# A change to a kernel

A Trainium2 kernel in raw Bass. Each change is traced through the code before it is run; then its result is given, and at the end why.

## The inputs

From the reference program:

~~~python
D_MODEL = 1024
BATCH = 1
SEQ = 2048
DEPTH = 1
DEC_BATCH = 8
DEC_SEQ = 4
PAST_LEN = 4096
PAGE_SIZE = 128
HEAD_DIM = 64
D_MIX = D_MODEL
D_CONV = (3 * D_MIX) // 8
N_MEM_HEADS = 4
D_MEMQ = N_MEM_HEADS * HEAD_DIM
D_SWA = D_MIX - D_CONV - D_MEMQ
N_SWA_HEADS = D_SWA // HEAD_DIM
N_SWA_KV = 2
SWA_GROUP = N_SWA_HEADS // N_SWA_KV
D_SWA_KV = N_SWA_KV * HEAD_DIM
N_MEM = 256
CONV_WIDTH = 3
WINDOW = 128
BLOCK = 128
RMS_EPS = 1e-6
NEG_INF = -1e30
SPLIT_SIZES = (D_CONV, D_CONV, D_CONV, D_CONV, D_SWA, D_SWA_KV, D_SWA_KV, D_SWA, D_MEMQ, D_MEMQ)
D_IN = sum(SPLIT_SIZES)
kernel_name = "hymba_conv_swa_sink_alibi_memxattn_step"
_drawn_inputs = setup_inputs
def setup_inputs(seed: int = 0) -> dict:
    key = jax.random.key(seed)
    ks = jax.random.split(key, 20)
    f32 = jnp.float32
    swa_buf = min(WINDOW, PAST_LEN)
    nrm = lambda k, shape, s=1.0: jax.random.normal(k, shape, f32) * s
    return {
        "x_prompt": nrm(ks[0], (BATCH, SEQ, D_MODEL)),
        "x_sample": nrm(ks[1], (DEC_BATCH, DEC_SEQ, D_MODEL)),
        "mem_prompt": nrm(ks[2], (BATCH, N_MEM, D_MODEL)),
        "state_conv": nrm(ks[3], (DEPTH, DEC_BATCH, CONV_WIDTH - 1, D_CONV)),
        "cache_swa_k": nrm(ks[4], (DEPTH, DEC_BATCH, swa_buf, N_SWA_KV, HEAD_DIM)),
        "cache_swa_v": nrm(ks[5], (DEPTH, DEC_BATCH, swa_buf, N_SWA_KV, HEAD_DIM)),
        "cache_mem_k": nrm(ks[6], (DEPTH, DEC_BATCH, N_MEM, N_MEM_HEADS, HEAD_DIM)),
        "cache_mem_v": nrm(ks[7], (DEPTH, DEC_BATCH, N_MEM, N_MEM_HEADS, HEAD_DIM)),
        "pre_norm_g": 1.0 + nrm(ks[8], (DEPTH, D_MODEL), 0.05),
        "post_norm_g": 1.0 + nrm(ks[9], (DEPTH, D_MODEL), 0.05),
        "w_in": nrm(ks[10], (DEPTH, D_MODEL, D_IN), D_MODEL ** -0.5),
        "conv_w": nrm(ks[11], (DEPTH, CONV_WIDTH, D_CONV), CONV_WIDTH ** -0.5),
        "attn_sinks": nrm(ks[12], (DEPTH, N_SWA_HEADS), 0.5),
        "mem_norm_g": 1.0 + nrm(ks[13], (DEPTH, D_MODEL), 0.05),
        "w_mem_k": nrm(ks[14], (DEPTH, D_MODEL, D_MEMQ), D_MODEL ** -0.5),
        "w_mem_v": nrm(ks[15], (DEPTH, D_MODEL, D_MEMQ), D_MODEL ** -0.5),
        "w_out": nrm(ks[16], (DEPTH, D_MIX, D_MODEL), D_MIX ** -0.5),
    }
def setup_inputs(seed=0):
    import zlib
    import numpy as np
    out = dict(_drawn_inputs(seed))
    spreads = {}
    factors = {'attn_sinks': 8.0}
    for name, (base, spread) in spreads.items():
        noise = np.random.default_rng([zlib.crc32(name.encode()), seed]).standard_normal(out[name].shape)
        drawn = base * np.exp(spread * noise) if base else spread * noise
        out[name] = __import__('jax').numpy.asarray(drawn.astype(out[name].dtype))
    for name, factor in factors.items():
        out[name] = (out[name] * factor).astype(out[name].dtype)
    return out
~~~

## The kernel

This version passes the check below. Parts that the changes do not touch are left out, as marked.

~~~python
from contextlib import ExitStack
import concourse.bass as bass
import numpy as np
from concourse import mybir
F32 = mybir.dt.float32
F32R = mybir.dt.float32r
ALU = mybir.AluOpType
ACT = mybir.ActivationFunctionType
AX = mybir.AxisListType
P = 128
D = 1024
KT = D // P
HD = 64
NQ = 4
TP = 512
NBLK = TP // P
NSEQ, ST = 8, 4
NS = NSEQ * ST
GS = 4
TG = GS * ST
NH, NKV, G = 6, 2, 3
MH = 4
NM = 256
W = 128
# ... lines 25 to 27 left out
SCALE = HD ** -0.5
# ... lines 29 to 166 left out
HALF_OF = [slice(0, HD), slice(HD, P)]
LAST_ROWS = [(b, slice(0, D)) for b in range(NBLK - 1)] + [(NBLK - 1, slice(h * FH, (h + 1) * FH)) for h in range(2)]
def layer(nc, x_prompt, x_sample, mem_rows, xt_d, xts_d, mt_d, weights, state_d, kt_d, cache_v, mkt_d, cache_mv, ck_old,
          cv_old, gains, post_g, post_gs, cw_d, sinks, sink_s_d, xs_q, quarters_d, ident_d, bias_d, seen_d, bias_s_d, y_prompt, y_sample, conv_p, k_p,
          v_p, mk_p, mv_p, conv_s, k_old, k_new, v_old, v_new):
    with ExitStack() as ctx:
# ... lines 173 to 186 left out
        y_hi, y_lo = sb("y_hi", [P, KT, TP], F32R), sb("y_lo", [P, KT, TP], F32R)
# ... lines 188 to 206 left out
        q_sb = sb("q_sb", [P, G, TP])
        mq_sb = sb("mq_sb", [P, 2, TP])
        k_sb = sb("k_sb", [P, W + TP])
        v_sb = sb("v_sb", [P, 1 + NBLK, NKV, HD])
# ... lines 211 to 218 left out
        pt = sb("pt", [P, NKV, 2, G, P])
# ... lines 220 to 229 left out
        gate = sb("gate", [P, 5, TP])
# ... lines 231 to 256 left out
        o_sum, mo_sum = sb("o_sum", [P, G, P]), sb("mo_sum", [P, 2 * P])
# ... lines 258 to 266 left out
        osel, mosel = sb("osel", [P, G, TG]), sb("mosel", [P, 2, TG])
        pj = [ctx.enter_context(nc.psum_tensor(f"pj{i}", [P, 512], F32)) for i in range(3)]
        pa = [ctx.enter_context(nc.psum_tensor(f"pa{i}", [P, 512], F32)) for i in range(5)]
# ... lines 270 to 284 left out
        sw_y32, sw_yhi, sw_y = sems("sw_y32 sw_yhi sw_y")
        mm_s, mm_max, mm_exp, mm_p, mm_turned, mm_pt, mm_pv = sems("mm_s mm_max mm_exp mm_p mm_turned mm_pt mm_pv")
        mm_y32, mm_yhi, mm_y = sems("mm_y32 mm_yhi mm_y")
# ... lines 288 to 336 left out
        def load_first(eng, i):
            ks = slice(4 * i * P, 4 * (i + 1) * P)
# ... lines 339 to 341 left out
        def _(sp):
# ... lines 343 to 380 left out
            for q in range(NQ):
                base, n_in = POS[q, "V0"], len(in_tiles(q))
                for t in range(4, n_in + 8 + 4):
# ... lines 384 to 386 left out
                    if t == 4 and q in (1, 2):
                        sp.wait_ge(proj_done, last_unit((q - 1, f"O1{KPS[-1]}")))
                        one = slice((q - 1) * GS, q * GS)
# ... lines 390 to 393 left out
                        for kt in range(2):
                            sp.dma_start(memv_c[:, kt], cache_mv[0, one, kt * P:(kt + 1) * P].rearrange(
# ... lines 396 to 456 left out
        def _(pool):
            step, need = chain(pool, pool_step)
            halves = [slice(a, a + D // 2) for a in range(0, D, D // 2)]
            quarters = [slice(a, a + D // 4) for a in range(0, D, D // 4)]
# ... lines 461 to 504 left out
            for b in range(NBLK):
                pool.wait_ge(o_means, NQ + b)
                one = slice(b, b + 1)
                pool.tensor_tensor(o_rstd[:, one], o_mean[:, one], neg_half[:, one], ALU.pow).then_inc(o_rstds, 1)
        @block.tensor
        def _(pe):
            def mm(out, lhsT, rhs, start, stop):
                return pe.matmul(out, lhsT, rhs, start=start, stop=stop)
            def spread_rstd(bank, a, n, ns, count):
                pe.wait_ge(diags, count)
                last = mm(pa[bank][:, 0:n], ones[:], diag[:, a:a + n], True, True)
                if ns:
                    last = mm(pa[bank][:, n:n + ns], ones[0:NS, :], diag[0:NS, TP:TH], True, True)
                last.then_inc(spread, 1)
            def terms(out, wh, wl, ah, al, first, last):
                mm(out, wh, ah, first, False)
                mm(out, wh, al, False, False)
                return mm(out, wl, ah, False, last)
            def sample_sums():
                pe.wait_ge(o_squares, 2 * NBLK * (SAMPLE_OUT + 1) + 2)
                pe.wait_ge(free_dve, FREE_DVE[SAMPLE_OUT, "O0", 2])
                mm(pa[2][:, 0:2], quarters_of[:], o_parts[:, NBLK, :], True, True).then_inc(s_sums, 1)
# ... lines 527 to 536 left out
            def sample_scores(q):
# ... lines 538 to 542 left out
                for s in range(GS):
                    mm(pa[3][32 * s:32 * s + 32, 0:P + TG], q_bd[:, g * GS + s, :], kt_s[:, s, :], True, True)
                for s in range(GS):
                    for p in range(2):
                        last = mm(pa[4][32 * s:32 * s + 32, 0:NM], mq_bd[:, g * GS + s, p, :], mkt_s[:, s, p, :],
                                  p == 0, p == 1)
                last.then_inc(ss_done, 1)
            def sample_turn(q):
# ... lines 551 to 553 left out
                for kt in range(2):
                    last = pe.transpose(pa[3][:, (2 + kt) * P:(3 + kt) * P], mprob_s[:, kt * P:(kt + 1) * P], ident[:])
                last.then_inc(sp_turned, 1)
            def sample_values(q):
                pe.wait_ge(spt_ready, q)
                for s in range(GS):
                    r = slice(32 * s, 32 * s + 32)
                    mm(pa[4][r, 0:P], pt_s[:, r], v_c[:, s, :], True, False)
                for s in range(GS):
                    r = slice(32 * s, 32 * s + 32)
                    mm(pa[4][r, 0:P], ptn_s[:, r], vn_t[q - 1][:], False, True)
                for kt in range(2):
                    for s in range(GS):
                        r = slice(32 * s, 32 * s + 32)
                        last = mm(pa[4][r, P:3 * P], mpt_s[:, kt, r], memv_c[:, kt, s, :], kt == 0, kt == 1)
# ... lines 569 to 572 left out
                    last = pe.transpose(pa[3][:, n * P:(n + 1) * P], o_s[:, n * P:(n + 1) * P], ident[:])
                last.then_inc(so_turned, 1)
            def swa_scores(q, i):
                if i == 0:
                    wait_used(pe, (q, "Q2", len(chunks(q)) - 1))
                    if q == SAMPLE_OUT + 1:
                        pe.wait_ge(s_mean, 1)
                    if q:
                        pe.wait_ge(free_dve, FREE_DVE[q - 1, "O1", out_blocks(q - 1) - 1])
                else:
                    pe.wait_ge(sw_y32, NBLK * q + i)
                for pair in range(0, NH, 2):
                    for e in range(2):
                        for h in SCORES[pair:pair + 2]:
                            r, place = HALF_OF[h // G], PLACE.index(h)
                            if h == 2 and e == 0:
                                pe.wait_ge(sw_s, NH * (NBLK * q + i) + 1)
                            a, own = (place % 2) * 2 * W + e * HD, i * P + e * HD
                            last = mm(pa[place // 2][HALF_OF[e], a:a + W + HD], q_sb[r, h % G, own:own + HD],
                                      k_sb[r, own:own + W + HD], True, True)
                            if e:
                                last.then_inc(sw_s, 1)
            def swa_turn(q, i):
                for a in range(3):
                    pe.wait_ge(sw_p, 3 * (NBLK * q + i) + a + 1)
                    for e in range(2):
                        last = pe.transpose(pa[a][:, e * P:(e + 1) * P], prob[:, 2 * a + e, 0:P], ident[:])
                    last.then_inc(sw_turned, 1)
            def swa_values(q, i):
# ... lines 602 to 611 stand in the diff
                wait_used(pe, (q, f"M{p}", len(chunks(q)) - 1))
                if i == 0 and q == 0:
                    pe.wait_ge(mv_ready, 2)
                elif i == 0:
                    pe.wait_ge(free_dve, FREE_DVE[q - 1, "O0", out_blocks(q - 1) - 1])
                    pe.wait_ge(h_ready, H_AT[q, 0, KT - 1])
                    pe.wait_ge(so_sel, min(q, 2))
                else:
                    pe.wait_ge(mm_y32, NBLK * q + i)
                for tb in range(2):
                    for e in range(2):
                        for hh in range(2):
                            at_q = gr * 2 * P + tb * P + e * HD
                            last = mm(pa[3 + hh][HALF_OF[e], tb * NM:(tb + 1) * NM], mq_sb[HALF_OF[hh], p, at_q:at_q + HD],
                                      mk_sb[HALF_OF[hh], p, :], True, True)
                last.then_inc(mm_s, 1)
            def mem_turn(q, i):
                for hh in range(2):
                    pe.wait_ge(mm_p, 2 * (NBLK * q + i) + hh + 1)
                    for kt in range(2):
                        for tb in range(2):
                            last = pe.transpose(pa[3 + hh][:, (2 * kt + tb) * P:(2 * kt + tb + 1) * P],
                                                mprob[:, 2 * hh + tb, kt * P:(kt + 1) * P], ident[:])
                    last.then_inc(mm_turned, 1)
            def mem_values(q, i):
                pe.wait_ge(mm_pt, 2 * (NBLK * q + i + 1))
                p = i % 2
                for kt in range(2):
                    for hh in range(2):
                        a = (2 * p + hh) * HD
                        last = mm(pa[3][HALF_OF[hh], 0:2 * P], mv_sb[:, kt, a:a + HD],
                                  mpt[:, hh, kt, :, :].rearrange("p a b -> p (a b)"), kt == 0, kt == 1)
                last.then_inc(mm_pv, 1)
# ... lines 645 to 679 left out
            def warm(n):
                for _ in range(n):
                    mm(pa[2][:, 0:P], ones[:], ones[:], True, True)
            def first_sums():
                pe.wait_ge(x_added, 1)
                for b in range(2):
                    last = mm(pa[4][:, b:b + 1], x_sq[:, 0, b * P:(b + 1) * P], ones[:, 0:1], True, True)
                last.then_inc(x_sums, 1)
            def project_mem(name, part):
# ... lines 689 to 703 left out
                else:
# ... lines 705 to 708 left out
                    rows = slice(b * P, (b + 1) * P)
                    for kk in (2 * (part % 2), 2 * (part % 2) + 1):
                        k = 4 * half + kk
                        out = pa[3 + b][:, 0:NM]
                        mm(out, m_hi[:, k, rows], wh[:, kk, :], k == 0, False)
                        mm(out, m_hi[:, k, rows], wl[:, kk, :], False, False)
                        last = mm(out, m_lo[:, k, rows], wh[:, kk, :], False, k == KT - 1)
# ... lines 716 to 721 left out
            def out_tile(q, half, kp, b):
# ... lines 723 to 737 left out
                if first and half == 0:
                    if b < 3:
                        pe.wait_ge(sw_y32, NBLK * (q + 1))
                    elif b == 3:
                        pe.wait_ge(mm_y32, NBLK * (q + 1))
# ... lines 743 to 750 left out
                for kk in range(2):
                    k = 2 * kp + kk
                    if b == NBLK:
                        raw = w_raw[n % RAW][:].rearrange("p (k f) -> p k f", k=2)
                        for g in range(4):
                            last = mm(out[g * NS:(g + 1) * NS, 0:P], y_s[:, k, :], raw[:, kk, g * P:(g + 1) * P],
                                      first and kk == 0, kp == KPS[-1] and kk == 1)
                        continue
                    yh, yl = y_hi[:, k, b * P:(b + 1) * P], y_lo[:, k, b * P:(b + 1) * P]
                    mm(out[:], yh, wh[:, kk, :], first and kk == 0, False)
                    mm(out[:], yh, wl[:, kk, :], False, False)
                    last = mm(out[:], yl, wh[:, kk, :], False, kp == KPS[-1] and kk == 1)
                last.then_inc(proj_done, 1)
            pe.wait_ge(ones_set, 1)
            for a in range(3):
                for c in range(4):
                    mm(pa[a][:, c * P:(c + 1) * P], ones[:], ones[:], True, True)
            warm(WARM)
            project_first(0)
            first_sums()
            project_first(1)
            spread_rstd(4, 256, 256, NS, 2)
            pe.wait_ge(ident_loaded, 16)
            for q in range(NQ):
                for t, name in enumerate(in_tiles(q)):
                    for part in range(4):
                        s = 4 * t + part
                        if name in MEM_TILES:
                            project_mem(name, part)
                        elif q or name not in FIRST:
                            per = 4 // len(chunks(q))
                            project(q, name, part // per, part % per)
                        if q == 0 and s == M_AT:
                            wait_used(pe, (0, "K0", 1))
                            spread_rstd(1, 0, NM, 0, 3)
                        if s == 0 and q == SAMPLE_OUT + 1:
                            sample_sums()
                        if q in (1, 2):
                            if s == SM_S:
                                sample_scores(q)
                            if s == SM_T:
                                sample_turn(q)
                            if s == SM_V:
                                sample_values(q)
                            if s == SM_O:
# ... lines 796 to 803 stand in the diff
                                if i == 0:
                                    nat_turn(q)
# ... lines 806 to 813 stand in the diff
                            for b in range(NBLK):
                                out_tile(q, half, kp, b)
                        for b in range(NBLK):
                            for kp in KPS[2:]:
                                out_tile(q, half, kp, b)
                        continue
                    for o, kp in enumerate(KPS):
                        for b in range(out_blocks(q)):
                            out_tile(q, half, kp, b)
        @block.scalar
        def _(act):
            def copy(out, in_, scale=1.0):
                return act.activation(out, in_, ACT.Copy, scale=scale)
            def first_square(b, rows=P):
                act.wait_ge(first_loaded[b], 16)
                act.activation(first_rows[0:rows, b, :], first_rows[0:rows, b, :], ACT.Square,
                               accum_out=ssq[0:rows, b:b + 1]).then_inc(squares, 1)
            def row_square(q, b):
                n = STAT[q, b]
                act.wait_ge(row_loaded, (n - 6) * 16)
                act.activation(x_row[:], x_row[:], ACT.Square, accum_out=ssq[:, n:n + 1]).then_inc(squares, 1)
            def h_hi_of(q, c, k):
                if q:
                    act.wait_ge(x_scaled, H_AT[q, c, k] - UNSCALED)
                elif k % 2 == 0:
                    act.wait_ge(xt_loaded[4 * c + k // 2], 16)
                if (q, c, k) == (0, 1, 0):
                    act.wait_ge(xts_loaded, 16)
                copy(piece(h_hi, q, c, k), x_piece(q, c, k), gain[:, 0, k:k + 1]).then_inc(h_his, 1)
            def m_hi_of(k):
                act.wait_ge(m_scaled, k + 1)
                copy(m_hi[:, k, :], m_t[:, k, :], gain[:, 1, k:k + 1]).then_inc(m_his, 1)
            def evac(q, name, c):
# ... lines 847 to 858 left out
                if name[:2] == "MK":
                    copy(mk_sb[:, int(name[2]), :], ps[:, 0:NM]).then_inc(free_act, 1)
                elif name == "K0":
                    act.wait_ge(carried, q)
                    copy(k_sb[:, W + a:W + a + n], ps[:, 0:n]).then_inc(free_act, 1)
                elif name[0] in "QM":
                    j = int(name[1])
                    copy((q_sb if name[0] == "Q" else mq_sb)[:, j, a:a + n], ps[:, 0:n], SCALE).then_inc(free_act, 1)
                elif name == "V0":
                    act.wait_ge(nat_turned, q)
                    copy(v_raw[:, a:a + n], ps[:, 0:n]).then_inc(free_act, 1)
# ... lines 870 to 876 left out
                elif name[:2] == "CC":
# ... lines 878 to 882 left out
                    copy(cc_t[:, a:a + n], ps[:, 0:n]).then_inc(free_act, 1)
            def memory_values():
                for kt in range(2):
                    act.wait_ge(proj_done, UNIT[0, "MV1", kt])
                    copy(mv_sb[:, kt, :], pa[3 + kt][:, 0:NM]).then_inc(mv_ready, 1)
            def values(q):
# ... lines 889 to 892 left out
                if q == 0:
                    for g in range(2):
                        copy(vn_t[g][:], pa[2][0:TG, (2 + g) * P:(3 + g) * P])
                for a in range(2):
                    last = copy(v_sb[:, 1 + 2 * a:3 + 2 * a, :, :].rearrange("p b v d -> p (b v d)"), pa[a][:, 2 * P:4 * P])
# ... lines 898 to 900 left out
                act.activation(prob_s[:], prob_s[:], ACT.Exp, bias=snmx[:], accum_out=ssum[:])
                act.activation(ssexp[:], sink_s[:], ACT.Exp, bias=snmx[:])
                act.activation(mprob_s[:], pa[4][:, 0:NM], ACT.Exp, bias=tnmx[:], accum_out=tsum[:]).then_inc(ss_exp, 1)
            def swa_exp(q, i):
                for a in range(3):
                    act.wait_ge(sw_max, 3 * (NBLK * q + i) + a + 1)
                    for h in (2 * a, 2 * a + 1):
                        last = act.activation(prob[:, h, 0:2 * W + 1], s_sb[:, h, 0:2 * W + 1], ACT.Exp,
                                              bias=nmx[:, h:h + 1], scale=-1.0, accum_out=den[:, h:h + 1])
                    last.then_inc(sw_exp, 1)
            def mem_exp(q, i):
                for hh in range(2):
                    act.wait_ge(mm_max, 2 * (NBLK * q + i) + hh + 1)
                    for u in (2 * hh, 2 * hh + 1):
                        last = act.activation(mprob[:, u, :], pa[3 + hh][:, (u % 2) * NM:(u % 2 + 1) * NM], ACT.Exp,
                                              bias=nmmx[:, u:u + 1], accum_out=msums[:, u:u + 1])
                    last.then_inc(mm_exp, 1)
            def mem_pt(q, i):
                for hh in range(2):
                    act.wait_ge(mm_turned, 2 * (NBLK * q + i) + hh + 1)
                    copy(mpt[:, hh, :, :, :].rearrange("p k t b -> p (k t b)"), pa[3 + hh][:]).then_inc(mm_pt, 1)
            def y_memory(q):
                act.wait_ge(nat_turned, q + 1)
                if q == 0:
                    act.wait_ge(mv_ready, 2)
                    act.wait_ge(v_stored, 16)
                if q in (1, 2):
                    act.wait_ge(so_sel, q)
                if q == NQ - 1:
# ... lines 930 to 942 stand in the diff
                a, n, ns = chunks(q)[c]
                act.wait_ge(cv_y32, CONV[q, j, c])
                last = copy(y_hi[:, j, a:a + n], g_t[:, a:a + n])
                if ns:
                    last = copy(y_s[:, j, :], g_t[:, TP:TH])
                last.then_inc(cv_yhi, 1)
            def out_square(q, half, b):
                bank = ((pa[b] if b < NBLK else pj[PJ[q, "O0", b]]) if half == 0 else
                        pj[PJ[q, "O1", b]] if b < 3 else pa[b - 3])
                act.wait_ge(proj_done, UNIT[q, f"O{half}{KPS[-1]}", b])
                n = FH if b < NBLK else P
                cols = slice(half * n, (half + 1) * n)
                junk = o_nat[:, b, cols] if b < NBLK else o_nat_s[:, cols]
                act.activation(junk, bank[:, 0:n], ACT.Square,
                               accum_out=o_parts[:, b, half:half + 1]).then_inc(o_squares, 1)
            def diag_of(group, first, n, sample=False):
                act.wait_ge(rstds, GROUP[group])
                a = SPAN[group][0]
                for b in range(n):
                    last = copy(diag[:, first + b * P:first + (b + 1) * P], ident[:], rstd[:, a + b:a + b + 1])
                if sample:
                    last = copy(diag[0:NS, TP:TH], ident[0:NS, 0:NS], rstd[0:NS, a + n:a + n + 1])
                last.then_inc(diags, 1)
            def keep(c):
                cols = slice(0, 2 * P) if c == 0 else slice(2 * P, TH)
                act.wait_ge(spread, 1 + c)
                copy(sp_r[:, cols], pa[3 + c][:, 0:cols.stop - cols.start])
                act.activation(sp_r2[:, cols], pa[3 + c][:, 0:cols.stop - cols.start], ACT.Square).then_inc(kept, 1)
            act.dma_start(gain[:], gains).then_inc(gain_loaded, 16)
# ... lines 972 to 981 left out
            copy(w_hi[1][:], w_raw[1][:]).then_inc(first_his, 1)
# ... lines 983 to 992 left out
                if b == 2:
                    keep(0)
            diag_of("b", 256, 2, True)
            keep(1)
            first_square(5)
            first_square(6)
            for q in range(NQ):
                for t, name in enumerate(in_tiles(q)):
                    for part in range(4):
                        s = 4 * t + part
                        per = 4 // len(chunks(q)) if name not in MEM_TILES else 4
                        if part % per == per - 1 and (q or name not in FIRST):
                            evac(q, name, part // per)
                            if name[:2] == "CB":
                                conv_hi(q, int(name[2]), part // per)
                        if q == 0 and s == M_AT - 4:
                            act.wait_ge(spread, 2)
                            diag_of("m", 0, 2)
                        if q + 1 < NQ and name == "CB1" and part == 1:
                            act.wait_ge(spread, 3 + q)
                            diag_of(q + 1, 0, NBLK)
                        if q == 0 and M_AT < s <= M_AT + 4:
                            for k in range(2 * (s - M_AT - 1), 2 * (s - M_AT)):
                                m_hi_of(k)
                        if q == 0 and name == "MV1" and part == 3:
                            memory_values()
                        if q in (1, 2) and s == SM_S:
                            sample_exp(q)
                        if q + 1 < NQ and part == 3 and t + 2 in STAT_TILES:
# ... lines 1022 to 1036 stand in the diff
                            for k in range(2 * (4 * half + o - 1), 2 * (4 * half + o)):
                                h_hi_of(q + 1, 0, k)
                    for b in range(out_blocks(q)):
                        out_square(q, half, b)
        @block.vector
        def _(dve):
            step, need = chain(dve, dve_step)
            def sub(out, whole, high):
                return dve.tensor_tensor(out, whole, high.bitcast(F32), ALU.subtract)
            def means_of(group):
                a, b = SPAN[group]
                dve.wait_ge(squares, b - N_FIRST)
                dve.tensor_scalar(mean[:, a:b], ssq[:, a:b], 1.0 / D, EPS, ALU.mult, ALU.add).then_inc(means, 1)
            def scale_x(q, c, k, bank):
                x = piece(x_t, q, c, k)
                if k == 0:
                    dve.wait_ge(spread, GROUP[q])
                if k % 2 == 0:
                    dve.wait_ge(xt_loaded[4 * c + k // 2], 16 * (q + 1))
                dve.tensor_tensor(x, x, pa[bank][:, 0:chunks(q)[c][1] + chunks(q)[c][2]], ALU.mult).then_inc(x_scaled, 1)
            def h_lo_of(q, c, k):
                dve.wait_ge(h_his, H_AT[q, c, k])
                dve.scalar_tensor_tensor(out=piece(h_lo, q, c, k), in0=x_piece(q, c, k), scalar=gain[:, 0, k:k + 1],
                                         in1=piece(h_hi, q, c, k).bitcast(F32), op0=ALU.mult,
                                         op1=ALU.subtract).then_inc(h_ready, 1)
            def first_lo():
                dve.wait_ge(first_his, 1)
                for a in range(0, D, 2 * P):
                    part = slice(a, a + 2 * P)
                    sub(w_lo[1][:, part], w_raw[1][:, part], w_hi[1][:, part]).then_inc(k_split, 1)
            def raw_evac(name, c):
                a, n, ns = chunks(0)[c]
                cols, width = slice(a, a + n + ns), n + ns
# ... lines 1070 to 1079 left out
                elif name[0] in "QM":
                    j = int(name[1])
                    if ns:
                        for e in range(2):
                            h = G * e + j if name[0] == "Q" else 2 * j + e
                            hs = slice(h * ST, (h + 1) * ST)
                            dve.scalar_tensor_tensor(
                                out=q_bd[HALF_OF[e], :, hs] if name[0] == "Q" else mq_bd[HALF_OF[e], :, j, hs],
                                in0=ps[HALF_OF[e], n:width].rearrange("p (s t) -> p s t", s=NSEQ), scalar=SCALE,
                                in1=r[HALF_OF[e], n:width].rearrange("p (s t) -> p s t", s=NSEQ), op0=ALU.mult, op1=ALU.mult)
# ... lines 1090 to 1099 left out
            def raw_gate(name, c):
                a, n, ns = chunks(0)[c]
                cols, width = slice(a, a + n + ns), n + ns
# ... lines 1103 to 1106 left out
                if name[0] == "Z":
                    j = int(name[1])
                    last = dve.scalar_tensor_tensor(out=gate[:, j, a:a + n], in0=tanh_t[:, t, 0:n], scalar=1.0,
# ... lines 1110 to 1128 left out
            def evac(q, name, c):
# ... lines 1130 to 1136 left out
                cols, width = slice(a, a + n + ns), n + ns
# ... lines 1138 to 1141 left out
                if name[0] == "Z" or name[:2] == "CZ":
                    i = HALF[q, name, c]
                    t = sum(HALF[key] < i and (key[1][0] == "Z" or key[1][:2] == "CZ") for key in HALF) % 2
                    if name[0] == "Z":
# ... lines 1146 to 1148 left out
                        last = dve.scalar_tensor_tensor(out=gate[:, j, a:a + n], in0=tanh_t[:, t, 0:n], scalar=1.0,
# ... lines 1150 to 1192 left out
            def conv_y(q, j, c):
                a, n, ns = chunks(q)[c]
                cols = slice(a, a + n + ns)
# ... lines 1196 to 1200 left out
            def conv_lo(q, j, c):
                a, n, ns = chunks(q)[c]
                dve.wait_ge(cv_yhi, CONV[q, j, c])
                sub(y_lo[:, j, a:a + n], g_t[:, a:a + n], y_hi[:, j, a:a + n]).then_inc(cv_y, 1)
# ... lines 1205 to 1232 left out
            def sample_select(q):
                dve.wait_ge(so_turned, q)
                for kv in range(NKV):
                    src = pa[3][HALF_OF[kv], 0:P].rearrange("p (s x) -> p s x", s=GS)[:, :, kv * G * ST:(kv + 1) * G * ST]
                    dve.tensor_copy(osel[HALF_OF[kv], :, :].rearrange("p g (s t) -> p s g t", s=GS),
                                    src.rearrange("p s (g t) -> p s g t", g=G))
                for hh in range(2):
                    for p in range(2):
                        src = pa[3][HALF_OF[hh], P + p * P:P + (p + 1) * P].rearrange("p (s x) -> p s x", s=GS)
                        h = (2 * p + hh) * ST
                        last = dve.tensor_copy(mosel[HALF_OF[hh], p, :].rearrange("p (s t) -> p s t", s=GS),
                                               src[:, :, h:h + ST])
                last.then_inc(so_sel, 1)
            def sample_y(q):
                g = slice((q - 1) * TG, q * TG)
# ... lines 1248 to 1252 left out
            def swa_max(q, i):
# ... lines 1254 to 1259 left out
                keys = slice(W if i == 0 and q == 0 else 0, 2 * W)
# ... lines 1261 to 1269 left out
            def swa_norm(q, i):
                for a in range(3):
                    hs = slice(2 * a, 2 * a + 2)
                    dve.wait_ge(sw_exp, 3 * (NBLK * q + i) + a + 1)
                    step(dve.reciprocal(rden[:, hs], den[:, hs]))
                    need(step(dve.tensor_tensor(prob[:, hs, 0:W], prob[:, hs, 0:W], prob[:, hs, W:2 * W], ALU.add)))
                    dve.tensor_tensor(prob[:, hs, 0:W], prob[:, hs, 0:W],
                                      rden[:, hs].unsqueeze(2).to_broadcast([P, 2, W]), ALU.mult).then_inc(sw_p, 1)
            def swa_pt(q, i):
                for a, out in enumerate((pt[:, 0, :, 0:2, :], pt[:, 1, :, 0:2, :], pt[:, :, :, 2, :])):
                    dve.wait_ge(sw_turned, 3 * (NBLK * q + i) + a + 1)
                    turned = pa[a][:, 0:2 * P].rearrange("p (e t) -> p e t", e=2)
                    dve.tensor_tensor(out if a < 2 else out.rearrange("p e k t -> p k e t"),
                                      turned.unsqueeze(1).to_broadcast([P, 2, 2, P]),
                                      seen[:].unsqueeze(2).to_broadcast([P, 2, 2, P]), ALU.mult).then_inc(sw_pt, 1)
            def mem_max(q, i):
                dve.wait_ge(mm_s, NBLK * q + i + 1)
                if i == 0 and q:
                    dve.wait_ge(y_stored, rows_stored(q - 1))
                for hh in range(2):
                    dve.tensor_reduce(nmmx[:, 2 * hh:2 * hh + 2], pa[3 + hh][:].rearrange("p (t k) -> p t k", t=2),
                                      AX.X, ALU.max, negate=True).then_inc(mm_max, 1)
            def mem_norm(q, i):
                for hh in range(2):
                    us = slice(2 * hh, 2 * hh + 2)
                    dve.wait_ge(mm_exp, 2 * (NBLK * q + i) + hh + 1)
                    need(step(dve.reciprocal(mrden[:, us], msums[:, us])))
                    dve.tensor_tensor(mprob[:, us, :], mprob[:, us, :],
                                      mrden[:, us].unsqueeze(2).to_broadcast([P, 2, NM]), ALU.mult).then_inc(mm_p, 1)
# ... lines 1299 to 1307 stand in the diff
            def mem_y32_of(q, i):
                gr, p = i // 2, i % 2
                dve.wait_ge(mm_pv, NBLK * q + i + 1)
                wait_gate(dve, (q, f"Z{3 + p}", len(chunks(q)) - 1))
                dve.scalar_tensor_tensor(out=mo_sum[:], in0=pa[3][:, 0:2 * P], scalar=0.5,
                                         in1=gate[:, 3 + p, gr * 2 * P:(gr + 1) * 2 * P], op0=ALU.mult,
                                         op1=ALU.mult).then_inc(mm_y32, 1)
            def mem_y_lo(q, i):
                gr, p = i // 2, i % 2
                cols = slice(gr * 2 * P, (gr + 1) * 2 * P)
                dve.wait_ge(mm_yhi, NBLK * q + i + 1)
                sub(y_lo[:, 6 + p, cols], mo_sum[:], y_hi[:, 6 + p, cols]).then_inc(mm_y, 1)
            def carry(q):
                dve.wait_ge(sw_pv, NBLK * (q + 1))
                dve.tensor_copy(k_sb[:, 0:W], k_sb[:, TP:TP + W])
                dve.tensor_copy(v_sb[:, 0, :, :], v_sb[:, NBLK, :, :]).then_inc(carried, 1)
            squares_before = [0]
            def out_rows(q, half, b):
                bank = ((pa[b] if b < NBLK else pj[PJ[q, "O0", b]]) if half == 0 else
                        pj[PJ[q, "O1", b]] if b < 3 else pa[b - 3])
                squares_before[0] += 1
                dve.wait_ge(o_squares, squares_before[0])
                n = FH if b < NBLK else P
                cols = slice(half * n, (half + 1) * n)
                out, g = (o_nat[:, b, cols], g_post[:, cols]) if b < NBLK else (o_nat_s[:, cols], g_post_s[:, cols])
                dve.tensor_tensor(out, bank[:, 0:n], g, ALU.mult).then_inc(free_dve, 1)
            def last_mean(b):
                dve.wait_ge(o_squares, squares_before[0] + 1)
                need(step(dve.tensor_reduce(o_sums[:, b:b + 1], o_parts[:, b, :], AX.X, ALU.add)))
# ... lines 1337 to 1371 left out
            dve.memset(v_sb[:, 0, :, :], 0.0)
# ... lines 1373 to 1395 left out
            for q in range(NQ):
                names = in_tiles(q)
                for t, name in enumerate(names):
                    for part in range(4):
# ... lines 1400 to 1414 left out
                            dve.wait_ge(const_loaded, N_CONST)
                            dve.tensor_copy(u_s[:, :, :, 0:2], st_in[:])
                        if q == 0 and s == M_AT:
                            for k in range(KT):
                                scale_m(k)
                                if k:
                                    m_lo_of(k - 1)
                            m_lo_of(KT - 1)
                        if s == 0 and q == SAMPLE_OUT + 1:
                            sample_mean()
                        if q and s == ROWS_AT:
                            if q == 1:
                                dve.wait_ge(post_loaded, 3 * 16)
                            final_rows(q - 1)
                        if q in (1, 2):
                            if s == SM_S - 1:
                                sample_keys(q)
                            if s == SM_S:
                                sample_max(q)
                            if s == SM_S + 3:
                                sample_norm(q)
                            if s == SM_T:
                                sample_pt(q)
                            if s == SM_V:
                                sample_rows(q)
                            if s == SM_O + 1:
                                sample_select(q)
                                sample_y(q)
                        if q + 1 < NQ and name == "CH1" and part == 3:
# ... lines 1444 to 1459 stand in the diff
                                mem_norm(q, i)
                if q + 1 < NQ:
                    carry(q)
                if q == 0:
                    dve.wait_ge(post_loaded, 3 * 16)
                for half in range(2):
                    for o in range(4):
                        if q + 1 < NQ and (half, o) in ((0, 1), (0, 2), (0, 3), (1, 0)):
                            for k in range(2 * (4 * half + o - 1), 2 * (4 * half + o)):
                                scale_x(q + 1, 0, k, 4)
                                if k:
                                    h_lo_of(q + 1, 0, k - 1)
                            if (half, o) == (1, 0):
                                h_lo_of(q + 1, 0, KT - 1)
                    for b in range(out_blocks(q)):
                        if half and q == NQ - 1:
                            last_mean(b)
                        out_rows(q, half, b)
                        if half and q == NQ - 1:
                            last_rows(b)
                if q + 1 < NQ:
                    out_means(q)
def constants():
    slopes = np.power(np.float32(2.0), -8.0 * np.arange(1, NH + 1, dtype=np.float32) / NH).astype(np.float32)
    def table(dist, valid):
        b = -(slopes[:, None, None] * np.abs(dist).astype(np.float32)[None])
        return np.where(valid[None], b, np.float32(NEG)).astype(np.float32)
    i, c = np.arange(W)[:, None], np.arange(2 * W)[None]
    dist = i + W - c
# ... lines 1489 to 1491 left out
    for s in range(GS):
# ... lines 1493 to 1495 left out
        own = np.concatenate([np.ones((1, W), bool), np.arange(TG)[None] // ST == s], 1)
        bias_s[32 * s:32 * s + NH * ST] = table(d, (d >= 0) & (d < W) & own).reshape(NH * ST, P + TG)
    seen = np.stack([np.tril(np.ones((W, W), np.float32), -1), np.triu(np.ones((W, W), np.float32))], 1)
    return {"quarters": np.tile(np.eye(NS, dtype=np.float32), (4, 4)), "ident": np.eye(P, dtype=np.float32), "bias": np.ascontiguousarray(bias), "seen": seen, "bias_s": bias_s}
def laid_out(a):
    pairs = np.concatenate([np.arange(h * HD, (h + 1) * HD) for g in range(G) for h in (g, G + g)])
# ... lines 1502 to 1506 left out
    tiles = [w_in.reshape(KT, P, 24, P).transpose(2, 1, 0, 3).reshape(24, P, D),
             a["w_mem_k"][0].reshape(KT, P, 2, P).transpose(2, 1, 0, 3).reshape(2, P, D),
             a["w_mem_v"][0].reshape(2, 4, P, NM).transpose(0, 2, 1, 3).reshape(2, P, D),
             w_out.reshape(4, 2, P, 2, FH).transpose(3, 0, 2, 1, 4).reshape(8, P, D)]
# ... lines 1511 to 1514 left out
    return {
# ... lines 1516 to 1524 left out
        "kt": a["cache_swa_k"][0].reshape(NSEQ, W, P).transpose(2, 0, 1),
# ... lines 1526 to 1543 left out
def returned(o):
    def window(kept, new):
        rows = new.T.reshape(NSEQ, ST, P)
        return np.concatenate([kept, rows], 1).reshape(1, NSEQ, W, NKV, HD)
    return (o["y_prompt"], o["y_sample"].reshape(4, NS, 2, P).transpose(1, 2, 0, 3).reshape(NSEQ, ST, D),
            o["conv_p"].transpose(2, 1, 0).reshape(1, 1, 2, DC),
            o["k_p"].T.reshape(1, 1, W, NKV, HD), o["v_p"].T.reshape(1, 1, W, NKV, HD),
            o["mk_p"].transpose(2, 1, 0).reshape(1, 1, NM, MH, HD),
            o["mv_p"].transpose(1, 0, 2).reshape(1, 1, NM, MH, HD),
# ... lines 1553 to 1569 left out
~~~

## The check

Each version is built for the chip and then run in the instruction-level simulator with its race detector on. The run must end, and the outputs must be finite and agree with the reference within bounds. A version can fail by a data race, a semaphore race, a deadlock, NaN or inf, wrong values, a read of memory that it has not written, or a refusal by the build. The simulator fills memory that was never written with NaN and refuses most reads of bytes that still belong to an earlier tile.

## Change 1, to the kernel above

~~~diff
--- before.py
+++ after.py
@@ -602,10 +602,13 @@
                 pe.wait_ge(sw_pt, 3 * (NBLK * q + i + 1))
                 if i == 0:
                     pe.wait_ge(nat_out, q + 1)
-                for kt in range(2):
+                for e in range(2):
                     for kv in range(NKV):
-                        last = mm(pa[1][HALF_OF[kv], 0:G * P], v_sb[:, i + kt, kv, :],
-                                  pt[:, kv, kt, :, :].rearrange("p a b -> p (a b)"), kt == 0, kt == 1)
+                        mm(pa[1 + e][HALF_OF[kv], 0:G * HD], v_sb[:, i + e, kv, :], pt[:, kv, e, :, HALF_OF[e]], True, False)
+                for e in range(2):
+                    for kv in range(NKV):
+                        last = mm(pa[1 + e][HALF_OF[kv], 0:G * HD], v_sb[HALF_OF[e], i + 1 - e, kv, :],
+                                  pt[HALF_OF[e], kv, 1 - e, :, HALF_OF[e]], False, True)
                 last.then_inc(sw_pv, 1)
             def mem_scores(q, i):
                 gr, p = i // 2, i % 2
@@ -796,8 +799,8 @@
                                 sample_rows_turn(q)
                         for i in range(NBLK):
                             if s == ATT_V[q, i]:
+                                mem_values(q, i)
                                 swa_values(q, i)
-                                mem_values(q, i)
                                 if i == NBLK - 1 and q + 1 < NQ:
                                     spread_rstd(4, 0, TP, 0, 3 + q + 1)
                             if s == ATT_T[q, i]:
@@ -806,8 +809,8 @@
                                 swa_turn(q, i)
                                 mem_turn(q, i)
                             if s == ATT_S[q, i]:
+                                mem_scores(q, i)
                                 swa_scores(q, i)
-                                mem_scores(q, i)
                 for half in range(2):
                     if half and q == NQ - 1:
                         for kp in KPS[:2]:
@@ -930,13 +933,13 @@
                     act.wait_ge(v_stored, 32)
             def swa_y_hi(q, i):
                 act.wait_ge(sw_y32, NBLK * q + i + 1)
+                copy(y_hi[:, 3:6, i * P:(i + 1) * P], o_sum[:]).then_inc(sw_yhi, 1)
+            def mem_y_hi(q, i):
+                act.wait_ge(mm_y32, NBLK * q + i + 1)
                 if i == 0:
                     y_memory(q)
                     if q:
                         act.wait_ge(proj_done, last_unit((q - 1, f"O1{KPS[-1]}")))
-                copy(y_hi[:, 3:6, i * P:(i + 1) * P], o_sum[:]).then_inc(sw_yhi, 1)
-            def mem_y_hi(q, i):
-                act.wait_ge(mm_y32, NBLK * q + i + 1)
                 gr, p = i // 2, i % 2
                 copy(y_hi[:, 6 + p, gr * 2 * P:(gr + 1) * 2 * P], mo_sum[:]).then_inc(mm_yhi, 1)
             def conv_hi(q, j, c):
@@ -1022,15 +1025,15 @@
                             row_square(q + 1, STAT_TILES.index(t + 2))
                         for i in range(NBLK):
                             if s == ATT_V[q, i]:
+                                mem_y_hi(q, i)
                                 swa_y_hi(q, i)
-                                mem_y_hi(q, i)
                             if s == ATT_T[q, i]:
                                 mem_pt(q, i)
                                 if i == 0:
                                     values(q)
                             if s == ATT_S[q, i]:
+                                mem_exp(q, i)
                                 swa_exp(q, i)
-                                mem_exp(q, i)
                 for half in range(2):
                     for o in range(4):
                         if q + 1 < NQ and (half, o) in ((0, 1), (0, 2), (0, 3), (1, 0)):
@@ -1299,9 +1302,12 @@
             def swa_y32_of(q, i):
                 dve.wait_ge(sw_pv, NBLK * q + i + 1)
                 wait_gate(dve, (q, "Z2", len(chunks(q)) - 1))
-                dve.scalar_tensor_tensor(out=o_sum[:], in0=pa[1][:, 0:G * P].rearrange("p (g t) -> p g t", g=G),
-                                         scalar=0.5, in1=gate[:, 0:3, i * P:(i + 1) * P], op0=ALU.mult,
-                                         op1=ALU.mult).then_inc(sw_y32, 1)
+                for e in range(2):
+                    own = slice(i * P + e * HD, i * P + (e + 1) * HD)
+                    last = dve.scalar_tensor_tensor(out=o_sum[:, :, HALF_OF[e]],
+                                                    in0=pa[1 + e][:, 0:G * HD].rearrange("p (g t) -> p g t", g=G),
+                                                    scalar=0.5, in1=gate[:, 0:3, own], op0=ALU.mult, op1=ALU.mult)
+                last.then_inc(sw_y32, 1)
             def swa_y_lo(q, i):
                 dve.wait_ge(sw_yhi, NBLK * q + i + 1)
                 sub(y_lo[:, 3:6, i * P:(i + 1) * P], o_sum[:], y_hi[:, 3:6, i * P:(i + 1) * P]).then_inc(sw_y, 1)
@@ -1444,16 +1450,16 @@
                             means_of(q + 1)
                         for i in range(NBLK):
                             if s == ATT_V[q, i]:
+                                mem_y32_of(q, i)
                                 swa_y32_of(q, i)
-                                mem_y32_of(q, i)
                             if s == ATT_V[q, i] + 1:
+                                mem_y_lo(q, i)
                                 swa_y_lo(q, i)
-                                mem_y_lo(q, i)
                             if s == ATT_T[q, i]:
                                 swa_pt(q, i)
                             if s == ATT_S[q, i]:
+                                mem_max(q, i)
                                 swa_max(q, i)
-                                mem_max(q, i)
                             if s == ATT_S[q, i] + 3:
                                 swa_norm(q, i)
                             if s == ATT_S[q, i] + 4:
~~~

### Trace

1. The hunks in order.
   - PE `swa_values`: one 384-column group in `pa[1]` becomes two 192-column groups in `pa[1]` and `pa[2]`, each a full-K matmul and a 64-row matmul.
   - PE loop: `mem_values` before `swa_values`, and `mem_scores` before `swa_scores`.
   - ACT: the `y_memory` and `proj_done` waits move from `swa_y_hi` to `mem_y_hi`.
   - ACT loop: `mem_y_hi` and `mem_exp` go first.
   - DVE `swa_y32_of`: two operations on `pa[1 + e]`, halves of `o_sum` and `gate`.
   - DVE loop: `mem_y32_of`, `mem_y_lo` and `mem_max` go first.

2. Do the halved key ranges keep every product? `seen` is `np.tril(..., -1)` for kt=0 (key j > query t, previous block `v_sb[:, i]`) and `np.triu` for kt=1 (j <= t, block i+1).
   - e=0, t in 0..63: the full matmul uses `v_sb[:, i]` with `pt[:, kv, 0]`. The short one uses `v_sb[0:64, i + 1]` with `pt[0:64, kv, 1]`. Dropped keys 64..127 of kt=1 have j > t, and so are zero.
   - e=1, t in 64..127: the full matmul uses block i+1 with kt=1. The short one uses `v_sb[64:128, i]` with kt=0. Dropped keys 0..63 fail j > t, and so are zero.
   - At q=0, i=0 slot 0 is set by `dve.memset(v_sb[:, 0, :, :], 0.0)`; at i=3 the slots are 3 and 4 of five. The sums are the same.

3. Are the operands legal? The moving operand `pt[:, kv, e, :, HALF_OF[e]]` is [128, 3, 64], 192 elements, with partitions from dim 0. The output is 64 partitions by 192 fp32, 768 bytes of a 2 KiB bank. In the short matmuls lhsT and rhs both start at partition 0 or 64. The output starts at 0 or 64, and K and M are 64. The rhs is three-dimensional against a flat output; element counts agree and nothing printed requires equal rank. This leaves a small builder uncertainty.

4. Can the written-bits go wrong? The Trainium skill's PSUM page says a first matmul clears the bank over the quadrants it writes. In `pa[1]`, kv=0 clears quadrants 0 and 1, and kv=1 clears 2 and 3. Each quadrant holds one group, and `pa[2]` is the same. The short matmul with start False adds on exactly the 192 columns just set. No second start falls between.

5. Do two row tiles write one bank at once? The PSUM page makes that a collision. The e=0 short matmuls use rows 0..63 into `pa[1]`; e=1 uses rows 64..127 into `pa[2]`. The full matmuls occupy all rows, so they are not disjoint row tiles beside a short one. Within one e, the kv outputs are different column tiles of the same row tile. The banks separate the only concurrent pair.

6. Is `pa[2]` free when `swa_values` writes it? Its earlier contents are the turned probabilities in columns 0:256, read by `swa_pt` at a=2. `pe.wait_ge(sw_pt, 3 * (NBLK * q + i + 1))` needs all three: 3 at q=0, i=0; 18 at q=1, i=1; 48 at q=3, i=3. ACT also reads `pa[2][0:TG, (2 + g) * P:(3 + g) * P]` in `values` at q=0. The tail of `values` is left out, but `pe.wait_ge(nat_out, q + 1)` stands before the first write. The `vn_t` copies precede the `v_sb` copies on ACT. `sample_sums` uses `pa[2][:, 0:2]`, and `swa_scores` at that q waits `s_mean` before the values are reached.

7. Who overwrites `pa[2]` next, and is DVE finished? For i=1..3, `swa_scores` waits `sw_y32 >= NBLK * q + i`; for q=1, i=1 that is 5, the count after block (1, 0). The increment now sits on the e=1 operation, the reader of `pa[2]`, and the e=0 reader precedes it in DVE's strict FIFO. After i=3, `out_tile` for b<3 waits `sw_y32 >= NBLK * (q + 1)`, covering b=2 into `pa[2]`. The guards count once per block, still true.

8. Does the DVE layout match? `pa[1 + e][:, 0:192]` becomes [128, 3, 64], column g*64+t, as the moving operand is walked. `o_sum[:, :, HALF_OF[e]]` and `gate[:, 0:3, own]` are [128, 3, 64]. For i=3, e=1, `own` is 448:512, the end of TP. Both halves fill `o_sum` before ACT's copy waits `sw_y32`. Each operation has one PSUM tensor input.

9. Does `mem_scores` ahead of `swa_scores` lose a guard? It no longer follows the `free_dve` O1 wait. It writes `pa[3]` and `pa[4]`. Half 0 uses `pa[3]` at b=3, covered by its own O0 wait. Half 1 uses `pj` for b<3 and then `pa[0]` and `pa[1]`, so O1 does not touch its banks. `scale_x` reads `pa[4]`, covered by `h_ready`; sample work is covered by `so_sel`. At q=0, `mv_ready >= 2` follows the memory-value reads. For i>0 `mm_y32` covers `pa[3]`, and `pa[4]` was released by the earlier `mm_pt` wait.

10. Does `mem_values` first lose one? It writes `pa[3]`, last read by `mem_pt`; `mm_pt >= 2 * (NBLK * q + i + 1)` covers both hh. The moved-past `sw_pt` and `nat_out` waits guard `pa[0]` to `pa[2]`. `spread_rstd(4, ...)` still follows both, and `pa[4]` was released by that `mm_pt` wait.

11. Do the moved ACT waits still stand before the first y write? At i=0 ACT now runs `mem_y_hi` first: `mm_y32`, `y_memory`, `proj_done`, then the copy into `y_hi[:, 6]`. `swa_y_hi` follows in ACT's order, so `y_hi[:, 3:6]` is also behind them. DVE's `mem_y_lo` waits `mm_yhi` and `swa_y_lo` waits `sw_yhi`, both later than `proj_done`. The old `y_lo` readers are finished.

12. Could the swapped order make a cycle? At ATT_S: PE `mem_scores` gives `mm_s`, DVE `mem_max` gives `mm_max`, ACT `mem_exp` runs, then the swa chain follows in the same order on all three. At ATT_V: `mm_pv`, `mm_y32`, `mem_y_hi`, then `sw_pv`, `sw_y32`, `swa_y_hi`. If ACT stalls in `y_memory`, PE and DVE can still finish both value steps in that phase, and `nat_turn` was issued at ATT_T. DVE's `y_stored` wait is for the previous group's rows, issued at ROWS_AT. The first lines of `swa_max` are left out; moving it later removes no wait in front of it.

13. Are single buffers reused safely? `mo_sum` and `o_sum` are rewritten by DVE only after its own y_lo steps waited for `mm_yhi` and `sw_yhi`. `mem_exp` rewrites `mprob` after `mm_max`, which follows `mm_s`, later on PE than the previous `mem_turn`. `carry` waits `sw_pv`; matmuls complete in program order by the Trainium skill's TensorE page, so the last one's increment covers all eight reads of `v_sb`.

14. No fault has been found. The riskiest new access is the second value bank, `pa[2]`. It is opened by the `sw_pt` and `nat_out` waits and closed by the `sw_y32` increment on the e=1 read. What remains is the three-dimensional moving operand and the left-out lines. The forecast is a pass.

Verdict before the run: it passes the check (chance of passing: 85 in 100).

### Result

The version passed the check.

## Why change 1 passed

A near version failed with a data race:

~~~text
PsumBankConflict: PSUM bank conflict (core 0): PE WRITE(pa1) and the earlier PE WRITE(pa1) both use PSUM bank 4, partitions 0-31, and nothing orders them: the earlier instruction is PE instruction #701 and engine PE is only synchronized with PE instructions through #620. PSUM collision: two Tensor Engine matmuls from different row tiles (stationary operands at SBUF partitions 0 and 64, tiling mode 64x64) write the same PSUM bank quadrant (partitions 0-63 and 0-63) without ordering. The PE array runs different row tiles of one tiling mode concurrently; on trn2 this is NRT error 1004 (PSUM_COLLISION) at 4 or more fp32 columns per matmul and silently wrong sums at 1-2 columns.
[cut]
~~~

From that version to this one:

~~~diff
--- before.py
+++ after.py
@@ -603,13 +603,11 @@
                 if i == 0:
                     pe.wait_ge(nat_out, q + 1)
-                out = pa[1][:, 0:G * P].rearrange("p (g t) -> p g t", g=G)
                 for e in range(2):
                     for kv in range(NKV):
-                        mm(out[HALF_OF[kv], :, HALF_OF[e]], v_sb[:, i + e, kv, :],
-                           pt[:, kv, e, :, HALF_OF[e]], e == 0, False)
+                        mm(pa[1 + e][HALF_OF[kv], 0:G * HD], v_sb[:, i + e, kv, :], pt[:, kv, e, :, HALF_OF[e]], True, False)
                 for e in range(2):
                     for kv in range(NKV):
-                        last = mm(out[HALF_OF[kv], :, HALF_OF[e]], v_sb[HALF_OF[e], i + 1 - e, kv, :],
-                                  pt[HALF_OF[e], kv, 1 - e, :, HALF_OF[e]], False, e == 1)
+                        last = mm(pa[1 + e][HALF_OF[kv], 0:G * HD], v_sb[HALF_OF[e], i + 1 - e, kv, :],
+                                  pt[HALF_OF[e], kv, 1 - e, :, HALF_OF[e]], False, True)
                 last.then_inc(sw_pv, 1)
             def mem_scores(q, i):
@@ -1305,7 +1303,10 @@
                 dve.wait_ge(sw_pv, NBLK * q + i + 1)
                 wait_gate(dve, (q, "Z2", len(chunks(q)) - 1))
-                dve.scalar_tensor_tensor(out=o_sum[:], in0=pa[1][:, 0:G * P].rearrange("p (g t) -> p g t", g=G),
-                                         scalar=0.5, in1=gate[:, 0:3, i * P:(i + 1) * P], op0=ALU.mult,
-                                         op1=ALU.mult).then_inc(sw_y32, 1)
+                for e in range(2):
+                    own = slice(i * P + e * HD, i * P + (e + 1) * HD)
+                    last = dve.scalar_tensor_tensor(out=o_sum[:, :, HALF_OF[e]],
+                                                    in0=pa[1 + e][:, 0:G * HD].rearrange("p (g t) -> p g t", g=G),
+                                                    scalar=0.5, in1=gate[:, 0:3, own], op0=ALU.mult, op1=ALU.mult)
+                last.then_inc(sw_y32, 1)
             def swa_y_lo(q, i):
                 dve.wait_ge(sw_yhi, NBLK * q + i + 1)
~~~

The easiest place to break is the pair of 64-row matmuls in `swa_values`. For e=0 the stationary is `v_sb[0:64, i + 1]`, row tile 0; for e=1 it is `v_sb[64:128, i]`, row tile 64. Both write the partitions of `HALF_OF[kv]`, and no wait stands between them.

The line that keeps this right is the output `pa[1 + e][HALF_OF[kv], 0:G * HD]`, which puts e=0 in `pa[1]` and e=1 in `pa[2]`. The near version wrote both through `out[HALF_OF[kv], :, HALF_OF[e]]`, a view of `pa[1]`. Its message names that bank, stationary operands at partitions 0 and 64, and output partitions 0-63. Disjoint columns did not help. The deciding rule is in the message and on the Trainium skill's PSUM page: different row tiles of one tiling mode may not write one bank and quadrant unordered. Before the change every matmul of `swa_values` used all 128 rows, so that function had no such pair.

The second bank is free because `sw_pt` counts all three `swa_pt` reads and `nat_out` follows the `vn_t` copies at q=0. It is held until `last.then_inc(sw_y32, 1)`, placed on the `pa[2]` reader. The `seen` mask makes the dropped key halves zero. Behaviour of the passing version on a chip: not run.

The trace in hindsight. The forecast was right. Step 5 decided it: it asked whether two row tiles share a bank and closed that on the e index of `pa[1 + e]`, the exact difference from the near version. Steps 6 and 7 closed the life of `pa[2]` on both sides, and step 2 the zero products.

The counts 5, 18 and 48, the 192 columns and the eight reads of `v_sb` recount correctly.

The result settles the doubt in step 3 about a three-dimensional moving operand with a flat output. Steps 6 and 12 rested partly on left-out lines, the tail of `values` and the start of `swa_max`; the simulator reported nothing there.

To carry over. When a full-height matmul is split into 64-row matmuls whose stationary operands start at partitions 0 and 64, check that unordered ones of one tiling mode write different PSUM banks or different quadrants; disjoint columns of one bank and quadrant do not separate them.
